# A change to a kernel

A Trainium2 kernel in Tile for eight cores. Each change is traced through the code before it is run; then its result is given, and at the end why.

## The inputs

From the reference program:

~~~python
D_MODEL = 1024
BATCH = 1
SEQ = 256
DEPTH = 2
GRID_W = 64
HEAD_DIM = 64
QUERY_BLOCK = 128
ROPE_THETA = 500000.0
ROPE_FRACTION = 4
LN_EPS = 1e-5
NA_HEADS = 4
NA_ROWS = 8
NA_COLS = 16
DIFF_HEADS = 4
DIFF_QK_DIM = 32
DIFF_V_DIM = 2 * DIFF_QK_DIM
POOL_WINDOWS = (2, 4, 8, 16)
POOL_GROUP = 64
POOL_WIDTH = len(POOL_WINDOWS) * POOL_GROUP
DIL_HEADS = 4
DIL_PATTERNS = ((128, 1), (512, 4), (2048, 16))
N_BRANCHES = 4
BRANCH_WIDTH = 256
COLS_NA = 3 * NA_HEADS * HEAD_DIM
COLS_DIFF = 2 * DIFF_HEADS * 2 * DIFF_QK_DIM + DIFF_HEADS * DIFF_V_DIM
COLS_POOL = POOL_WIDTH
COLS_DIL = len(DIL_PATTERNS) * 3 * DIL_HEADS * HEAD_DIM
COLS_GATE = N_BRANCHES * D_MODEL
IN_SPLITS = (COLS_NA, COLS_NA + COLS_DIFF, COLS_NA + COLS_DIFF + COLS_POOL,
             COLS_NA + COLS_DIFF + COLS_POOL + COLS_DIL)
IN_COLS = IN_SPLITS[-1] + COLS_GATE
N_GROUPS = 4
EXPERTS_PER_GROUP = 8
N_EXPERTS = N_GROUPS * EXPERTS_PER_GROUP
TOP_K = 2
D_EXPERT = 512
MOE_BLOCK = 128
def setup_float32(seed: int = 0) -> dict:
    key = jax.random.key(0)
    ks = jax.random.split(key, 23)
    def nrm(k, shape, scale):
        return jax.random.normal(k, shape, jnp.float32) * scale
    L = DEPTH
    return {
        'x': nrm(ks[0], (BATCH, SEQ, D_MODEL), 1.0),
        'emb_ln_g': 1.0 + nrm(ks[1], (D_MODEL,), 0.02),
        'emb_ln_b': nrm(ks[2], (D_MODEL,), 0.02),
        'w_in': nrm(ks[3], (L, D_MODEL, IN_COLS), D_MODEL ** -0.5),
        'b_gate': nrm(ks[4], (L, COLS_GATE), 0.02),
        'na_rpb': nrm(ks[5], (L, NA_HEADS, 2 * NA_ROWS - 1, 2 * NA_COLS - 1), 0.1),
        'diff_lam': nrm(ks[6], (L, 4, DIFF_QK_DIM), 0.1),
        'diff_subln_g': 1.0 + nrm(ks[7], (L, DIFF_V_DIM), 0.02),
        'pool_w': nrm(ks[8], (L, len(POOL_WINDOWS), POOL_GROUP, POOL_GROUP), POOL_GROUP ** -0.5),
        'pool_scale': 1.0 + nrm(ks[9], (L, POOL_WIDTH), 0.02),
        'w_branch': nrm(ks[10], (L, N_BRANCHES, BRANCH_WIDTH, D_MODEL), BETA * BRANCH_WIDTH ** -0.5),
        'w_out': nrm(ks[11], (L, D_MODEL, D_MODEL), BETA * D_MODEL ** -0.5),
        'ln1_g': 1.0 + nrm(ks[12], (L, D_MODEL), 0.02),
        'ln1_b': nrm(ks[13], (L, D_MODEL), 0.02),
        'router_group_w': nrm(ks[14], (L, D_MODEL, N_GROUPS), D_MODEL ** -0.5),
        'router_group_b': nrm(ks[15], (L, N_GROUPS), 0.01),
        'router_expert_w': nrm(ks[16], (L, D_MODEL, N_EXPERTS), D_MODEL ** -0.5),
        'router_expert_b': nrm(ks[17], (L, N_EXPERTS), 0.01),
        'expert_w_gate': nrm(ks[18], (L, N_EXPERTS, D_MODEL, D_EXPERT), D_MODEL ** -0.5),
        'expert_w_up': nrm(ks[19], (L, N_EXPERTS, D_MODEL, D_EXPERT), BETA * D_MODEL ** -0.5),
        'expert_w_down': nrm(ks[20], (L, N_EXPERTS, D_EXPERT, D_MODEL), BETA * D_EXPERT ** -0.5),
        'ln2_g': 1.0 + nrm(ks[21], (L, D_MODEL), 0.02),
        'ln2_b': nrm(ks[22], (L, D_MODEL), 0.02),
    }
def setup_float32(seed=0):
    import zlib
    import numpy as np
    out = dict(_drawn_inputs(seed))
    spreads = {}
    factors = {'b_gate': 8.0,
     'na_rpb': 25.1,
     'diff_lam': 8.0,
     'diff_subln_g': 29.196,
     'pool_scale': 26.596,
     'router_group_b': 47.977,
     'router_expert_b': 31.385}
    for name, (base, spread) in spreads.items():
        noise = np.random.default_rng([zlib.crc32(name.encode()), seed]).standard_normal(out[name].shape)
        drawn = base * np.exp(spread * noise) if base else spread * noise
        out[name] = jnp.asarray(drawn.astype(out[name].dtype))
    for name, factor in factors.items():
        out[name] = (out[name] * factor).astype(out[name].dtype)
    return out
def setup_inputs():
    return {k: jnp.asarray(v).astype(jnp.bfloat16) for k, v in setup_float32(0).items()}
~~~

## The kernel

This version passes the check below. Parts that the changes do not touch are left out, as marked.

~~~python
import math
import numpy as np
import ml_dtypes
from concourse import mybir
import concourse.bass as bass
BF = mybir.dt.bfloat16
F32 = mybir.dt.float32
ACT = mybir.ActivationFunctionType
OP = mybir.AluOpType
AX = mybir.AxisListType
RG = [list(range(8))]
ALPHA2 = 2.0 * (4.0 ** 0.25)
EPS = 1e-5
NEG = -1e30
L = 2
CAP = 64
ENG = (mybir.EngineType.PE, mybir.EngineType.Activation, mybir.EngineType.DVE)
SLOTS = (2, 0, 1)
QUARTERS = ((0, 0, 512), (0, 512, 512), (1, 0, 512), (1, 512, 256), (1, 768, 256))
def input_shard_spec():
    all8 = ("core_a", "core_b", "hbm")
    head = ("core_b", "hbm")
# ... lines 23 to 39 left out
CF = dict(nbig=(130, 1), t=(131, 1), omt=(132, 1),
          eps=(133, 1), colT=(134, 2), colO=(136, 1), teps=(157, 2), nomt=(159, 1), c123=(160, 3), scale=(144, 3), nscale=(147, 3), mhalf=(150, 1), epsp=(151, 4))
NF = 163
def _lam_init(l):
    return 0.8 - 0.6 * math.exp(-0.3 * l)
def _consts():
# ... lines 46 to 49 left out
    def put(arr, tab, c, name, val):
        o, n = tab[name]
        arr[c, :val.shape[0], o:o + n] = val.reshape(val.shape[0], n)
    eye = np.eye(128, dtype=np.float32)
    tok = np.arange(256)
    def rope_rows(dim, rot, scale_pos):
        half = rot // 2
        inv = np.exp(np.arange(half, dtype=np.float64) * (-2.0 * math.log(500000.0) / rot))
        ang = scale_pos.astype(np.float64)[:, None] * inv[None, :]
        cs, sn = np.cos(ang).T, np.sin(ang).T
        C = np.ones((dim, 256)); S = np.zeros((dim, 256)); partner = np.arange(dim)
        C[:half] = cs; C[half:rot] = cs
        S[:half] = -sn; S[half:rot] = sn
        partner[:half] = np.arange(half) + half
        partner[half:rot] = np.arange(half)
        return C, S, partner
    for c in range(8):
# ... lines 67 to 75 left out
        for slot in range(3):
# ... lines 77 to 80 left out
            else:
                c1, s1, p1 = rope_rows(32, 8, tok)
                C = np.zeros((64, 256)); S = np.zeros((64, 256))
# ... lines 84 to 102 left out
        if t == 0:
# ... lines 104 to 106 left out
            mask[2][(d % 16) != 0] = NEG
        else:
            col = tok % 64
            st = np.clip(col - 8, 0, 48)
# ... lines 111 to 117 left out
        PM = np.zeros((256, 256), np.float32)
# ... lines 119 to 125 left out
        put(b0, CB0, 0, "iota", np.tile(np.arange(64, dtype=np.float32), (128, 1)))
        pp = np.arange(128)
        one = np.ones((128, 1), np.float32)
        sc = np.float32(64 ** -0.5)
        sc = np.array([[sc, sc, sc] if t == 0 else [sc, 32 ** -0.5, 32 ** -0.5]], np.float32)
        put(cf, CF, c, "scale", one * sc)
        put(cf, CF, c, "nscale", -one * sc)
        put(cf, CF, c, "mhalf", one * -0.5)
        put(cf, CF, c, "epsp", one * np.array([[0, EPS, 0, 4 * EPS]], np.float32))
        put(cf, CF, c, "nbig", one * (NEG if t else 0.0))
        put(cf, CF, c, "t", one * t)
        put(cf, CF, c, "omt", one * (1 - t))
        low = (pp >= 64).astype(np.float32)[:, None]
        put(cf, CF, c, "teps", one * np.array([[t / 64.0, EPS if t else 1.0]], np.float32))
        put(cf, CF, c, "eps", np.where((low > 0) & (t == 1), EPS, 1.0).astype(np.float32))
        put(cf, CF, c, "colT", np.concatenate([low * t * (1 - _lam_init(l)) for l in range(L)], 1))
# ... lines 142 to 145 left out
def kernel(tc, ins, outs):
    nc = tc.nc
    out = outs[0]
    V, S, G, T = nc.vector, nc.scalar, nc.gpsimd, nc.tensor
# ... lines 150 to 157 left out
    with tc.sbuf_pool(name="c", bufs=1) as cp, tc.sbuf_pool(name="w", bufs=1) as wp, \
            tc.sbuf_pool(name="a", bufs=1) as ap_, tc.psum_pool(name="ps", bufs=1) as ps:
        nbank = [0]
        def pk(i, dt=F32):
            nbank[0] += 1
            return ps.tile([128, 512 if dt == F32 else 1024], dt, name=f"k{i}_{nbank[0]}", tag=f"k{i}", bufs=1)
        def warm(kb, n, w=512):
            t = pk(kb)
            for _ in range(n):
                T.matmul(t[:, 0:w], cst0[:, 0:128], cst0[:, 0:w], start=True, stop=True)
        cnt = [0]
        def sb(shape, dt, tag, bufs=1):
            cnt[0] += 1
            return ap_.tile(shape, dt, name=f"{tag}_{cnt[0]}", tag=tag, bufs=bufs)
        xt = cp.tile([128, 256], BF, name="xt")
        nc.sync.dma_start(out=xt[:], in_=bass.AP(ins["x"], 0, [[256, 4], [1024, 32], [1, 256]]))
        BLK = cp.tile([128, 128], F32, name="BLK")
        nc.scalar.dma_start(out=BLK[:], in_=d4[:, :])
        lng = cp.tile([128, 3, 2, 2, 256], BF, name="lng")
        for k, nm in enumerate(("emb_ln_g", "emb_ln_b")):
            nc.scalar.dma_start(out=lng[:, 0, 0, k], in_=bass.AP(ins[nm], 0, [[256, 4], [0, 32], [1, 256]]))
        cst0 = cp.tile([128, N0], BF, name="cst0s")
        nc.scalar.dma_start(out=cst0[:], in_=d0[:, :])
        pid = nc.sync.partition_id()
        tt_ = pid // 4
        cst3 = cp.tile([128, NF], F32, name="cst3s")
        nc.sync.dma_start(out=cst3[:], in_=d3[bass.ds(pid, 1)].rearrange("o p f -> (o p) f"))
        def F(name, i=0, n=None):
            o, w = CF[name]
            return cst3[:, o + i:o + i + (n or 1)]
        def B0(name):
            o, w = CB0[name]
            return cst0[:, o:o + w]
        paced, pending, window, queued = [], [], [4], []
        def wdma(out, in_):
            if pending:
                o, i = pending.pop(0)
                nc.sync.dma_start(out=o, in_=i)
            d = nc.sync.dma_start(out=out, in_=in_)
            if len(paced) >= window[0]:
                tc.add_manual_dep(d.ins, paced[-window[0]].ins.name,
                                  mybir.DependencyInfo(mybir.DependencyClass.Sync, mybir.DependencyReason.DATA),
                                  reason="pace")
            paced.append(d)
            return d
        w_in = ins["w_in"]
        def load_att(l, between=None):
            watt = wp.tile([128, 8, 640], BF, name=f"watt{l}", tag="watt", bufs=1)
            src = w_in[l].rearrange("(k p) c -> p k c", p=128)
            cols = []
            for slot in range(3):
                for i, base in enumerate((0, 256, 512)):
                    a = 1792 + 768 * slot + base
                    b = (0, 768, 768)[slot] + base
                    cols.append((a, b))
            pos = {0: 0, 3: 64, 1: 128, 4: 192, 6: 256, 7: 320, 2: 384, 5: 448, 8: 512}
            for i in (6, 7, 0, 3, 1, 4, 2, 5, 8):
                if i == 0 and between:
                    between()
                a, b = cols[i]
                off = nc.s_assert_within(pid * 64 + a + tt_ * (b - a - 256), 0, 8128, skip_runtime_bounds_check_because="index math")
                wdma(out=watt[:, :, pos[i]:pos[i] + 64], in_=src[:, :, bass.ds(off, 64)])
            off = nc.s_assert_within(pid * 64 + 1536 - tt_ * 256, 0, 8128, skip_runtime_bounds_check_because="index math")
            wdma(out=watt[:, :, 576:640], in_=src[:, :, bass.ds(off, 64)])
            return watt
        def within(x, hi):
            return nc.s_assert_within(x, 0, hi, skip_runtime_bounds_check_because="index math")
        n_lo = within(3 - 3 * tt_, 3)
        n_hi = within(2 - tt_, 3)
        goff = [within(7168 + pid * 256 - tt_ * 4096, 7936), within(6144 + pid * 256 - tt_ * 2048, 7936)]
        broff = [within(24 + pid * 2 - tt_ * 32, 30), within(16 + pid * 2 - tt_ * 16, 30)]
        def load_gate(l):
            wg = wp.tile([128, 8, 2, 256], BF, name=f"wgt{l}", tag="wgt", bufs=1)
            src = w_in[l].rearrange("(k p) c -> p k c", p=128)
            for half in range(2):
                for k2 in range(2):
                    wdma(out=wg[:, 4 * k2:4 * k2 + 4, half, :], in_=src[:, 4 * k2:4 * k2 + 4, bass.ds(goff[half], 256)])
            wb = wp.tile([128, 4, 256], BF, name=f"wbr{l}", tag="wbr", bufs=1)
            for half, n in ((0, n_lo), (1, n_hi)):
                wdma(out=wb[half * 64:half * 64 + 64],
                     in_=ins["w_branch"][l, bass.ds(n, 1)].rearrange("o (h p) d -> p (o h) d", p=64))
            wo = wp.tile([128, 2, 1024], BF, name=f"wo{l}", tag="wo", bufs=1)
            for k2 in range(2):
                wdma(out=wo[:, k2], in_=ins["w_out"][l, k2 * 128:k2 * 128 + 128, :])
            return wg, wb, wo
        def load_experts(l):
            for e in range(4):
                exps[l, e] = (wp.tile([128, 8, 512], BF, name=f"eg{l}{e}", tag="eg", bufs=4),
                              wp.tile([128, 8, 512], BF, name=f"eu{l}{e}", tag="eu", bufs=4),
                              wp.tile([128, 4, 1024], BF, name=f"ed{l}{e}", tag="ed", bufs=4))
            order = [(e, q, i) for e in range(4) for q in range(4) for i in (0, 1)]
            order += [(e, q, 2) for p in (0, 2) for q in range(4) for e in (p, p + 1)]
            for e, q, i in order:
                nm = ("expert_w_gate", "expert_w_up", "expert_w_down")[i]
                kk = 4 if i == 2 else 8
                src = ins[nm][l, e].rearrange("(k p) c -> p k c", p=128)
                s = slice(q * kk // 4, (q + 1) * kk // 4)
                queued.append((exps[l, e][i][:, s, :], src[:, s, :]))
        def feed(n, after=None):
            for k in range(n):
                o, i = queued.pop(0)
                d = wdma(o, i)
                if after is not None and k == 0:
                    tc.add_manual_dep(d.ins, after.ins.name,
                                      mybir.DependencyInfo(mybir.DependencyClass.Sync, mybir.DependencyReason.DATA),
                                      reason="pace")
        cst1 = cp.tile([128, N1], BF, name="cst1s")
        watt = [load_att(0, lambda: wdma(cst1[:], d1[bass.ds(pid, 1)].rearrange("o p f -> (o p) f"))), None]
        def B1(name):
            o, w = CB1[name]
            return cst1[:, o:o + w]
        rows = cp.tile([42, 128], BF, name="rows")
        G.memset(rows[:], 0.0)
        cst2 = cp.tile([128, N2], BF, name="cst2s")
        wdma(cst2[:], d2[bass.ds(pid, 1)].rearrange("o p f -> (o p) f"))
        def load_rows(start):
            for l in range(L):
                for half in range(2):
                    r0 = l * 4 + half * 2
                    start(out=rows[r0:r0 + 2, :], in_=ins["b_gate"][l].rearrange("(c p) -> c p", p=128)[bass.ds(broff[half], 2), :])
            start(out=rows[8:10, 64:128], in_=ins["diff_subln_g"][:, :])
            start(out=rows[10:26, :], in_=ins["ln1_g"].rearrange("l (k p) -> (l k) p", p=128))
            start(out=rows[26:42, :], in_=ins["ln1_b"].rearrange("l (k p) -> (l k) p", p=128))
        def B2(name):
            o, w = CB2[name]
            return cst2[:, o:o + w]
        ident = B0("ident")
        pid_t = nc.vector.partition_id()
        t4 = nc.s_assert_within(pid_t // 4 * 4, 0, 4, skip_runtime_bounds_check_because="index math")
        nab = cp.tile([128, 2, L, 256], BF, name="nab")
        dlam = cp.tile([128, L, 4, 32], BF, name="dlam")
        pwr = cp.tile([64, L, 64], BF, name="pwr")
        psr = cp.tile([64, L, 64], BF, name="psr")
        rw = cp.tile([128, L, 8, 36], BF, name="rw")
        rb = cp.tile([32, L, 36], BF, name="rb")
        def attn_params(l, start):
            for r in range(4):
                start(
                    out=nab[64 * (r % 2):64 * (r % 2) + 64, r // 2, l].rearrange("p (a b) -> p a b", a=4),
                    in_=bass.AP(ins["na_rpb"], l * 465 + (7 - r) * 31 - 48, [[1, 64], [31, 4], [1, 64]]))
            if l == 0:
                start(out=dlam[:], in_=bass.AP(ins["diff_lam"], 0, [[0, 128], [1, L * 128]]))
                start(out=pwr[:], in_=ins["pool_w"].rearrange("l o c e -> c (l o) e"))
                start(out=psr[:], in_=bass.AP(ins["pool_scale"], 0, [[0, 64], [1, L * 64]]))
        def mlp_params(l, start):
            start(out=rw[:, l, :, 0:4], in_=ins["router_group_w"][l].rearrange("(k p) c -> p k c", p=128))
            start(out=rw[:, l, :, 4:36], in_=ins["router_expert_w"][l].rearrange("(k p) c -> p k c", p=128))
            start(out=rb[:, l, 0:4], in_=bass.AP(ins["router_group_b"], l * 4, [[0, 32], [1, 4]]))
            start(out=rb[:, l, 4:36], in_=bass.AP(ins["router_expert_b"], l * 32, [[0, 32], [1, 32]]))
            for i, nm in enumerate(("ln1", "ln2")):
                for k, gb_ in enumerate("gb"):
                    start(out=lng[:, 1 + i, l, k], in_=bass.AP(ins[f"{nm}_{gb_}"], l * 1024, [[256, 4], [0, 32], [1, 256]]))
        def later(out, in_):
            pending.append((out, in_))
        exps = {}
        attn_params(0, nc.sync.dma_start)
        load_rows(later)
# ... lines 315 to 325 left out
        def derive():
            lt = cp.tile([128, 4, 32], F32, name="lt")
            dl4 = dlam[:].rearrange("p l (a b) d -> p (l a) b d", b=2)
            G.tensor_mul(lt[:], dl4[:, :, 0, :], dl4[:, :, 1, :])
            ls = cp.tile([128, 4], F32, name="ls")
            V.reduce_sum(ls[:], lt[:], axis=AX.X)
            le = cp.tile([128, 4], F32, name="le")
            S.activation(le[:], ls[:], ACT.Exp)
            coef = cp.tile([128, L, 5], F32, name="coef")
            G.memset(coef[:], 1.0)
            for l in range(L):
                lam = cp.tile([128, 1], F32, name=f"lam{l}")
# ... lines 338 to 341 left out
            pw = cp.tile([64, L, 64], BF, name="pw")
# ... lines 343 to 345 left out
        def derive_rows():
            pb = pk(4, BF)
            T.transpose(pb[:, 0:42], rows[:, :], ident[0:42, 0:42])
            gb = cp.tile([128, 8], F32, name="gb")
            V.tensor_scalar(gb[:], pb[:, 0:8], 0.5, None, OP.mult)
            gl = cp.tile([128, 32], F32, name="gl")
            V.tensor_copy(gl[:], pb[:, 10:42])
            gsub = cp.tile([128, 2], F32, name="gsub")
            V.tensor_mul(gsub[:], pb[:, 8:10], F("colT", 0, 2))
            V.tensor_scalar(gsub[:], gsub[:], F("colO"), None, OP.add)
            return gb, gl, gsub
        def router_tables(l):
            wf = sb([128, 8, 36], F32, "wf")
# ... lines 359 to 364 left out
            V.tensor_copy(bB[:], gl[:, 16 + l * 8:24 + l * 8].unsqueeze(2).broadcast_to([128, 8, 32]))
            pg = pk(6)
            for i in range(2):
                for kc in range(8):
                    T.matmul(pg[0:32, 0:36], B0("ONES")[:, 0:32], wh[:, i, kc, :], start=(i == 0 and kc == 0), stop=(i == 1 and kc == 7))
            for kc in range(8):
                T.matmul(pg[0:32, 64:100], bB[:, kc, :], rw[:, l, kc, :], start=(kc == 0), stop=(kc == 7))
            gs = sb([32, 2, 36], F32, "gs")
            V.tensor_copy(gs[:, 0], pg[0:32, 0:36])
            V.tensor_add(gs[:, 1], pg[0:32, 64:100], rb[:, l, :])
            return wh, gs
        def layer_norm(v, st, eps, i, li, kb, pre=None, mid=None, late=None):
            sq = sb([128, 256], F32, "sq")
            def square():
                S.activation(sq[:], v[:], ACT.Square, accum_out=st[:, 1:2])
            if pre:
                pre(st, square)
            else:
                square()
            pst = pk(kb)
            T.matmul(pst[:, 0:2], BLK[:], st[:, 0:2], start=True, stop=True)
            mv = sb([128, 4], F32, "mv", 2)
            if mid:
                mid()
            else:
                warm(6, 3, 256)
            V.tensor_add(mv[:, 0:2], pst[:, 0:2], F("epsp", 2 * eps, 2))
            V.scalar_tensor_tensor(mv[:, 2:3], mv[:, 0:1], mv[:, 0:1], mv[:, 1:2], OP.mult, OP.subtract, reverse1=True)
            G.tensor_tensor(mv[:, 3:4], mv[:, 2:3], F("mhalf"), OP.pow)
            x1 = sb([128, 256], F32, "x1")
            V.scalar_tensor_tensor(x1[:], v[:], mv[:, 0:1], lng[:, i, li, 0, :], OP.subtract, OP.mult)
            hb = sb([128, 256], BF, "hb", 2)
            last = V.scalar_tensor_tensor(hb[:], x1[:], mv[:, 3:4], lng[:, i, li, 1, :], OP.mult, OP.add)
            if late:
                late(mv)
            if i == 1 and li == 1:
                feed(5, last)
            def full():
                h32 = sb([128, 256], F32, "h32", 2)
                V.scalar_tensor_tensor(h32[:], x1[:], mv[:, 3:4], lng[:, i, li, 1, :], OP.mult, OP.add)
                return h32
            return hb, mv, full
        def exchange(dst, src, **kw):
            with tc.collective(replica_groups=RG, shared_outs=[dst], sems=1) as cc:
                inc = cc.remote_dma_broadcast_einops(dst, src, remote_sem=cc.sems[0], **kw)
                cc.wait_inc(cc.sems[0], inc, acquire=[dst])
        def gates_of(lg, sm, li):
            V.reduce_max(sm[:, 0:1], lg[:, 0:4], axis=AX.X)
            V.tensor_scalar(sm[:, 4:8], lg[:, 0:4], sm[:, 0:1], NEG, OP.is_lt, OP.mult)
# ... lines 414 to 420 left out
            eg4 = sb([32, 4], F32, "eg4")
            S.activation(eg4[:], lg[:, 0:4], ACT.Exp, bias=sm[:, 1:2], accum_out=sm[:, 2:3])
            S.activation(ee[:], em[:], ACT.Exp, bias=sm[:, 16:17])
            V.reciprocal(sm[:, 18:19], sm[:, 2:3])
            eg = sb([32, 32], F32, "egm")
            V.scalar_tensor_tensor(eg[:], em[:], sm[:, 9:10], ee[:], OP.is_ge, OP.mult, accum_out=sm[:, 17:18])
            gg = sb([32, 32], F32, "gg", 2)
            V.reciprocal(sm[:, 19:20], sm[:, 17:18])
            last = V.tensor_scalar(gg[:], eg[:], sm[:, 19:20], sm[:, 18:19], OP.mult, OP.mult)
            if li == 1:
                feed(len(queued), last)
            return gg
        def gather_hT(hb):
            tp = pk(6, BF)
            for cc_ in range(2):
                T.transpose(tp[:, cc_ * 128:cc_ * 128 + 128], hb[:, cc_ * 128:cc_ * 128 + 128], ident)
            hTl = sb([128, 256], BF, "hTl", 2)
            V.tensor_copy(hTl[:], tp[:, 0:256])
            hT = sb([128, 8, 256], BF, "hall")
            exchange(hT[:], hTl[:], repeat="R p f -> S p R f")
            return hT
        def reduce_tokens(part, h32, tag, fill=None):
# ... lines 443 to 445 left out
            if fill:
                fill()
            pv = pk(5)
            sel = B0("selT").rearrange("p (u m) -> p u m", u=2)
            for u in range(2):
# ... lines 451 to 457 left out
        with tc.manual_schedule(engines={mybir.EngineType.PE, mybir.EngineType.Activation, mybir.EngineType.DVE, mybir.EngineType.SP}):
# ... lines 459 to 464 left out
            for l in range(L):
                W = watt[l]
                wg, wb, wo = gates_w[l]
                def mov(kc):
                    j, c2 = kc // 2, kc % 2
                    return hT[:, :, c2 * 128 + j * 32:c2 * 128 + j * 32 + 32]
                mk = B2("mask").rearrange("p (s n) -> p s n", s=3)
                sS = [pk(0), pk(1), pk(2)]
                def masks():
                    for sl in range(3):
                        T.matmul(sS[sl][:], ident, mk[:, sl, :], start=True, stop=False)
                    for q in range(2):
                        T.matmul(sS[0][:, q * 256:q * 256 + 256], B2("identb"), nab[:, q, l, :], start=False, stop=False)
                if l > 0:
                    masks()
                    warm(3, 6)
                else:
                    warm(3, 8)
                hTv = sb([128, 4, 2, 256], BF, "xs")
                for c2 in range(2):
                    V.tensor_copy(
                        hTv[:, :, c2, :].rearrange("p j (r w) -> p j r w", r=8),
                        hT[:, :, c2 * 128:c2 * 128 + 128].rearrange("p r (j w) -> p j r w", j=4))
                p12, p3, pr, pvv = pk(4), pk(5), pk(7), pk(6)
                raw = sb([128, 768], BF, "raw")
                qa = sb([128, 2, 256], BF, "qa")
# ... lines 491 to 497 left out
                def two(x):
                    return x.unsqueeze(1).broadcast_to([128, 2, 256])
                def project(blk, dst):
                    for kc in range(8):
                        T.matmul(dst, W[:, kc, blk * 128:blk * 128 + 128], mov(kc), start=(kc == 0), stop=(kc == 7))
                def values(t2):
                    for kc in range(8):
                        T.matmul(pvv[:, t2 * 256:t2 * 256 + 256], hTv[:, kc // 2, kc % 2, t2 * 128:t2 * 128 + 128],
                                 W[:, kc, 384:640], start=(kc == 0), stop=(kc == 7))
                project(2, p3[:, 0:256])
                S.copy(raw[:, 512:768], p3[:, 0:256])
                project(0, p12[:, 0:256])
                T.matmul(p3[:, 256:512], B1("P3"), raw[:, 512:768], start=True, stop=True)
                V.tensor_mul(qa3[:], raw[:, 512:768], B1("C3"))
                V.tensor_mul(qb3[:], p3[:, 256:512], B1("S3"))
# ... lines 513 to 527 left out
                def score(sl, q):
                    d = sS[sl][:, q * 256:q * 256 + 256]
                    if sl < 2:
                        pr_ = slice(64 * sl, 64 * sl + 64)
                        T.matmul(d, qk12[pr_, 0, q * 128:q * 128 + 128], qk12[pr_, 1, :], start=False, stop=(q == 1))
                    else:
                        T.matmul(d, qk3[0:64, q * 128:q * 128 + 128], k3s[:], start=False, stop=(q == 1))
                for q in range(2):
                    score(2, q)
# ... lines 537 to 542 left out
                E = sb([128, 2, 3, 256], BF, "E")
# ... lines 544 to 551 left out
                dd = sb([128, 2, 3], F32, "dd")
                ds_ = sb([128, 2], F32, "ds")
                dlt = sb([64, 256], BF, "dlt")
                for sl in SLOTS:
                    V.reduce_max(mx[:, :, sl], sS[sl][:].rearrange("p (q n) -> p q n", q=2), axis=AX.X)
                    V.tensor_scalar(nb[:, :, sl], mx[:, :, sl], F("nscale", sl), None, OP.mult)
                    for q in range(2):
                        S.activation(E[:, q, sl, :], sS[sl][:, q * 256:q * 256 + 256], ACT.Exp, bias=nb[:, q, sl:sl + 1],
                                     scale=F("scale", sl), accum_out=den[:, q, sl:sl + 1])
                V.tensor_reduce(nbm[:], nb[:], op=OP.min, axis=AX.X)
                V.tensor_sub(dd[:], nb[:], nbm[:].unsqueeze(2).broadcast_to([128, 2, 3]))
                S.activation(ex[:].rearrange("p q s -> p (q s)"), dd[:].rearrange("p q s -> p (q s)"), ACT.Exp, scale=F("nomt"))
                V.tensor_copy(dlt[:], sh[0:64, 256:512])
                if l == 0:
                    coef, pw = derive()
                pgs = [pk(5), pk(6)]
                def gate(half, ch):
                    for kc in range(8):
                        T.matmul(pgs[half][:, ch * 256:ch * 256 + 256], wg[:, kc, half, ch * 128:ch * 128 + 128], mov(kc), start=(kc == 0), stop=(kc == 7))
                po = pk(3)
                pts = {}
                def flip(sl, kb):
                    tp = pk(kb, BF)
                    for q in range(2):
                        for kc in range(2):
                            T.transpose(tp[:, kc * 256 + q * 128:kc * 256 + q * 128 + 128], E[:, q, sl, kc * 128:kc * 128 + 128], ident)
                    pt = sb([128, 2, 256], BF, "pt", 3)
                    if sl != SLOTS[2]:
                        V.tensor_copy(pt[:].rearrange("p a n -> p (a n)"), tp[:, 0:512])
                    else:
                        S.copy(pt[:, 0, :], tp[:, 0:256])
                        V.tensor_copy(pt[:, 1, :], tp[:, 256:512])
                    pts[sl] = pt
                def attend(sl):
                    for q in range(2):
                        for kc in range(2):
                            T.matmul(po[:, q * 256 + sl * 64:q * 256 + sl * 64 + 64], pts[sl][:, kc, q * 128:q * 128 + 128],
                                     vv[:, kc, sl, :], start=(sl == SLOTS[0] and q == 0 and kc == 0), stop=(sl == SLOTS[2] and kc == 1 and q == 1))
                gate(0, 0)
                gate(0, 1)
                pl_ = pk(4)
                plo = sb([128, 2, 64], F32, "plo")
                for q in range(2):
                    T.matmul(pl_[:, q * 64:q * 64 + 64], dlt[:, q * 128:q * 128 + 128], pw[:, l, :], start=True, stop=True)
                S.copy(plo[:].rearrange("p q d -> p (q d)"), pl_[:, 0:128])
                flip(SLOTS[0], 7)
                gate(1, 0)
# ... lines 599 to 616 left out
                osq = sb([128, 2, 64], F32, "osq")
                ms = sb([128, 2, 2], F32, "ms")
                yt2 = sb([128, 2, 2, 64], BF, "yt2")
                for q in range(2):
                    S.activation(oA[:, q], p4[:, q, 0, :], ACT.Copy, scale=ww[:, q, 0:1])
                for q in range(2):
                    V.scalar_tensor_tensor(oB[:, q], p4[:, q, 2, :], ww[:, q, 4:5], plo[:, q], OP.mult, OP.add)
                for q in range(2):
                    V.scalar_tensor_tensor(oB[:, q], p4[:, q, 1, :], ww[:, q, 3:4], oB[:, q], OP.mult, OP.add)
                for q in range(2):
                    V.scalar_tensor_tensor(osq[:, q], oB[:, q], 1.0, oB[:, q], OP.mult, OP.mult, accum_out=ms[:, q, 0:1])
                V.tensor_scalar(ms[:, :, 1], ms[:, :, 0], F("teps", 0), F("teps", 1), OP.mult, OP.add)
                G.tensor_tensor(ms[:, :, 0], ms[:, :, 1], F("mhalf").broadcast_to([128, 2]), OP.pow)
                for q in range(2):
                    V.scalar_tensor_tensor(oA[:, q], p4[:, q, 1, :], ww[:, q, 1:2], oA[:, q], OP.mult, OP.add)
                for q in range(2):
                    V.scalar_tensor_tensor(yt2[:, q, 0, :], p4[:, q, 2, :], ww[:, q, 2:3], oA[:, q], OP.mult, OP.add)
                if l == 0:
                    gb, gl, gsub = derive_rows()
                V.tensor_mul(yt2[:, :, 1, :], oB[:], ms[:, :, 0:1].broadcast_to([128, 2, 64]))
                warm(7, 10 if l else 6)
                tp = pk(4, BF)
                for q in range(2):
                    T.transpose(tp[:, q * 128:q * 128 + 128], yt2[:, q].rearrange("p h d -> p (h d)"), ident)
                yT = sb([128, 256], BF, "yT", 2)
                V.tensor_scalar(yT[:], tp[:, 0:256], gsub[:, l:l + 1], None, OP.mult)
                warm(7, 10)
                yall = sb([128, 8, 256], BF, "ye")
                exchange(yall[:], yT[:], repeat="R p f -> S p R f")
                th = sb([128, 2, 512], BF, "th")
                for half in range(2):
                    for ch in range(2):
                        S.activation(th[:, half, ch * 256:ch * 256 + 256], pgs[half][:, ch * 256:ch * 256 + 256], ACT.Tanh,
                                     bias=gb[:, l * 4 + half * 2 + ch:l * 4 + half * 2 + ch + 1], scale=0.5)
                V.tensor_scalar(th[:], th[:], 1.0, None, OP.add)
                pj = [pk(0), pk(1)]
                ymine = sb([128, 2, 3, 256], BF, "E")[:].rearrange("p a b n -> p (a b) n")[:, 0:4, :]
                for h in (0, 2):
                    V.tensor_copy(ymine[:, h:h + 2], yall[:, bass.ds(t4 + h, 2), :])
                for ch in range(2):
                    for h in range(4):
                        for half in range(2):
                            hs = slice(half * 64, half * 64 + 64)
                            T.matmul(pj[half][:, ch * 256:ch * 256 + 256], wb[hs, h, ch * 128:ch * 128 + 128], ymine[hs, h, :],
                                     start=(h == 0), stop=(h == 3))
                mg = sb([128, 2, 512], BF, "mg")
                pjb = sb([128, 512], BF, "pjb")
                mrg = sb([128, 2, 256], BF, "mrg")
                for ch in range(2):
                    cs = slice(ch * 256, ch * 256 + 256)
                    S.copy(pjb[:, cs], pj[1][:, cs])
                    V.tensor_mul(mg[:, 0, cs], th[:, 0, cs], pj[0][:, cs])
                    V.tensor_mul(mg[:, 1, cs], th[:, 1, cs], pjb[:, cs])
                    V.tensor_add(mrg[:, ch].rearrange("p (u r w) -> p r u w", u=2, r=8),
                                 mg[:, 0, cs].rearrange("p (r u w) -> p r u w", r=8, u=2),
                                 mg[:, 1, cs].rearrange("p (r u w) -> p r u w", r=8, u=2))
                warm(5, 2)
                mixp = sb([128, 2, 1024], BF, "yp")
                px4 = [pk(i) for i in (2, 3, 7, 4, 6)]
                for ch in range(2):
                    for q, (u, o, w) in enumerate(QUARTERS):
                        T.matmul(px4[q][:, 0:w], mrg[:, ch, u * 128:u * 128 + 128], wo[:, ch, o:o + w], start=(ch == 0), stop=(ch == 1))
                for q, (u, o, w) in enumerate(QUARTERS):
                    last = (V.tensor_copy if q in (1, 4) else S.copy)(mixp[:, u, o:o + w], px4[q][:, 0:w])
                if l == 1:
                    feed(4, last)
                tabs = []
                v, st = reduce_tokens(mixp, h32, "yr", fill=lambda: (warm(1, 5), tabs.append(router_tables(l))))
                wh, gs = tabs[0]
                vh = sb([128, 2, 256], BF, "vh")
                tpv = [pk(0, BF), pk(3, BF)]
                vT = sb([128, 4, 128], BF, "vT")
                pl = pk(1)
                lg = sb([32, 36], F32, "lg")
                sm = sb([32, 32], F32, "sm", 2)
                def turn(i):
                    for c2 in range(2):
                        T.transpose(tpv[i][:, c2 * 128:c2 * 128 + 128], vh[:, i, c2 * 128:c2 * 128 + 128], ident)
                    S.copy(vT[:, 2 * i:2 * i + 2].rearrange("p a n -> p (a n)"), tpv[i][:, 0:256])
                def split(st_, sq_):
                    V.tensor_copy(vh[:, 0], v[:])
                    V.tensor_sub(vh[:, 1], v[:], vh[:, 0])
                    sq_()
                    turn(0)
                def logits():
                    turn(1)
                    for k in range(24):
                        iv, iw, kc = ((0, 0), (0, 1), (1, 0))[k // 8] + (k % 8,)
                        j, c2 = kc // 2, kc % 2
                        T.matmul(pl[0:32, 0:36], vT[:, iv * 2 + c2, j * 32:j * 32 + 32], wh[:, iw, kc, :], start=(k == 0), stop=(k == 23))
                def lg12(mv):
                    V.scalar_tensor_tensor(lg[:], gs[:, 0], mv[0:32, 0:1], pl[0:32, 0:36], OP.mult, OP.subtract)
                    V.scalar_tensor_tensor(lg[:], lg[:], mv[0:32, 3:4], gs[:, 1], OP.mult, OP.add)
# ... lines 710 to 721 left out
                grf = gr_f
                warm(6, 12)
                mk8 = sb([128, 8], BF, "mk8")
                V.tensor_scalar(mk8[:], grf, 0.0, None, OP.is_gt)
                pc = pk(2)
                T.matmul(pc[:, 0:8], B0("U"), mk8[:], start=True, stop=False)
                T.matmul(pc[:, 4:8], B0("ONES"), mk8[:, 0:4], start=False, stop=True)
                T.matmul(pc[:, 8:12], B0("ONES"), mk8[:, 0:4], start=True, stop=False)
                T.matmul(pc[:, 8:12], B0("ONES"), mk8[:, 4:8], start=False, stop=True)
                yp = sb([128, 2, 1024], BF, "yp")
                grb = grf.unsqueeze(2).broadcast_to([128, 8, 64])
                over = []
                pob = sb([128, 8], F32, "pob")
                def routed(p):
# ... lines 736 to 738 left out
                    for u in range(2):
                        V.scalar_tensor_tensor(sel[:, u].rearrange("p (e s) -> p e s", s=64),
                                               (pc if first else pob)[:, u * 4:u * 4 + 4].unsqueeze(2).broadcast_to([128, 4, 64]), 512.0 - 64 * p,
                                               B0("iota").unsqueeze(1).broadcast_to([128, 4, 64]), OP.add, OP.is_equal)
                    (G if first else V).tensor_mul(gsel[:].rearrange("p u (e s) -> p (u e) s", s=64),
                                                   sel[:].rearrange("p u (e s) -> p (u e) s", s=64), grb)
                    xs = sb([128, 8, 256], BF, "xs")
                    for k2 in range(4):
                        px = pk((3, 4, 5, 7)[k2])
                        for i in range(2):
                            for u in range(2):
                                T.matmul(px[:, i * 256:i * 256 + 256], hall[:, k2, u, i * 128:i * 128 + 128], sel[:, u, :],
                                         start=(u == 0), stop=(u == 1))
                        (S.copy if k2 % 2 == 0 else V.tensor_copy)(xs[:, 2 * k2:2 * k2 + 2, :].rearrange("p a n -> p (a n)"), px[:])
                    if first:
                        V.tensor_copy(pob[:], pc[:, 0:8])
                        cnt_ = sb([1, 1], F32, "cnt")
                        cni = sb([1, 1], mybir.dt.int32, "cni", 2)
                        V.reduce_max(cnt_[:], pc[0:1, 8:12], axis=AX.X)
                        V.tensor_copy(cni[:], cnt_[:])
                        over.append(cni)
                    def up(e):
                        eg_, eu_, ed_ = exps[l, e]
                        pgu = pk(e)
                        for kc in range(8):
                            for i, wt in enumerate((eg_, eu_)):
                                for m in range(4):
                                    T.matmul(pgu[:, i * 256 + m * 64:i * 256 + m * 64 + 64], wt[:, kc, m * 128:m * 128 + 128],
                                             xs[:, kc, e * 64:e * 64 + 64], start=(kc == 0 and i == 0 and m == 0),
                                             stop=(kc == 7 and i == 1 and m == 3), skip_group_check=True)
                        tg = sb([128, 256], F32, "tg", 2)
                        S.activation(tg[:], pgu[:, 0:256], ACT.Tanh, scale=0.5)
                        p1 = sb([128, 256], F32, "p1", 2)
                        V.scalar_tensor_tensor(p1[:], tg[:], 1.0, pgu[:, 0:256], OP.add, OP.mult)
                        hh = sb([128, 4, 64], BF, "hh", 4)
                        V.tensor_mul(hh[:].rearrange("p a n -> p (a n)"), p1[:], pgu[:, 256:512])
                        return hh
                    ye = sb([128, 2, 1024], BF, "ye")
                    def down(pr2, hx):
                        for hf in range(2):
                            py = pk(4 + hf + 2 * pr2)
                            for m in range(4):
                                for i in range(2):
                                    T.matmul(py[64 * i:64 * i + 64, :], hx[i][:, m, :], exps[l, 2 * pr2 + i][2][:, m, hf * 512:hf * 512 + 512],
                                             start=(m == 0), stop=(m == 3), tile_position=(0, 64 * i))
                            (S.copy if hf == pr2 else V.tensor_copy)(ye[:, pr2, hf * 512:hf * 512 + 512], py[:])
                    hx = [up(0), up(1), up(2)]
                    tp = pk(6, BF)
                    for pr2 in range(2):
                        for u in range(2):
                            T.transpose(tp[:, (pr2 * 2 + u) * 128:(pr2 * 2 + u) * 128 + 128], gsel[:, u, pr2 * 128:pr2 * 128 + 128], ident)
                    gsT = sb([128, 2, 2, 128], BF, "gsT")
                    S.copy(gsT[:].rearrange("p a b n -> p (a b n)"), tp[:, 0:512])
                    hx.append(up(3))
                    down(0, hx[0:2])
                    down(1, hx[2:4])
                    for q, (u, o, w) in enumerate(QUARTERS):
                        px = pk(q)
                        for pr2 in range(2):
                            T.matmul(px[:, 0:w], gsT[:, pr2, u, :], ye[:, pr2, o:o + w], start=(pr2 == 0), stop=(pr2 == 1))
                        d = yp[:, u, o:o + w]
                        if first:
                            (V.tensor_copy if q in (1, 4) else S.copy)(d, px[:, 0:w])
                        else:
                            V.tensor_add(d, d, px[:, 0:w])
                routed(0)
                most = nc.values_load(over[0][0:1, 0:1], engines=ENG, min_val=0, max_val=256,
                                      skip_runtime_bounds_check_because="a count of 256 tokens")
                with tc.If(most > CAP):
                    for p in range(1, 4):
                        routed(p)
                v, st = reduce_tokens(yp, h32, "yr", fill=lambda: warm(7, 3, 256))
                hb, mv, full = layer_norm(v, st, 1, 2, l, 4)
                if l + 1 < L:
                    hT = gather_hT(hb)
                    h32 = full()
            fin = sb([128, 4, 2, 256], BF, "hall")
            exchange(fin[:].rearrange("p j u c -> p (j u c)"), hb[:], repeat="R (w t) c -> S (R t) (w c)", sizes=dict(w=8))
            for u in range(2):
                nc.sync.dma_start(out=bass.AP(out, u * 16 * 1024, [[32 * 1024, 8], [1024, 16], [256, 4], [1, 256]]), in_=fin[:, :, u, :])
~~~

## The check

Each version is built for the chip and then run in the instruction-level simulator with its race detector on. The run must end, and the outputs must be finite and agree with the reference within bounds. A version can fail by a data race, a semaphore race, a deadlock, NaN or inf, wrong values, a read of memory that it has not written, or a refusal by the build. The simulator fills memory that was never written with NaN and refuses most reads of bytes that still belong to an earlier tile. Tile gives a tile its slot at its first write; tiles of one tag take their slots in the order in which the code first writes them, while other ready work may be reordered; a deadlock over slots is found when the kernel is built. The race detector takes semaphore waits and drains, with what follows from them, as order. Queue order serves between TensorE's matmuls and transposes, except in the row-tile case below; on another engine it does not order a compute instruction's write after an earlier compute instruction's read, whatever the distance. It also counts as data races, when nothing orders them, two engines on one PSUM bank and 32-partition quadrant, reads included; two matmuls from different row tiles of one tiling mode into one bank and quadrant; and two Pool instructions in which different Q7 cores both read or both write the same 16 partitions, the cores being counted from each operand's start partition. A wait on an engine's compute instruction covers its earlier compute instructions. Most reads of SBUF or PSUM bytes last written under another tensor's name are refused, padding included.

## Change 1, to the kernel above

~~~diff
--- before.py
+++ after.py
@@ -229,16 +229,19 @@
         def load_gate(l):
             wg = wp.tile([128, 8, 2, 256], BF, name=f"wgt{l}", tag="wgt", bufs=1)
             src = w_in[l].rearrange("(k p) c -> p k c", p=128)
+            np_ = 1 if l == 0 else 2
             for half in range(2):
-                for k2 in range(2):
-                    wdma(out=wg[:, 4 * k2:4 * k2 + 4, half, :], in_=src[:, 4 * k2:4 * k2 + 4, bass.ds(goff[half], 256)])
+                for k2 in range(np_):
+                    ks = slice(8 // np_ * k2, 8 // np_ * (k2 + 1))
+                    wdma(out=wg[:, ks, half, :], in_=src[:, ks, bass.ds(goff[half], 256)])
             wb = wp.tile([128, 4, 256], BF, name=f"wbr{l}", tag="wbr", bufs=1)
             for half, n in ((0, n_lo), (1, n_hi)):
                 wdma(out=wb[half * 64:half * 64 + 64],
                      in_=ins["w_branch"][l, bass.ds(n, 1)].rearrange("o (h p) d -> p (o h) d", p=64))
             wo = wp.tile([128, 2, 1024], BF, name=f"wo{l}", tag="wo", bufs=1)
-            for k2 in range(2):
-                wdma(out=wo[:, k2], in_=ins["w_out"][l, k2 * 128:k2 * 128 + 128, :])
+            for k2 in range(np_):
+                ks = slice(2 // np_ * k2, 2 // np_ * (k2 + 1))
+                wdma(out=wo[:, ks], in_=ins["w_out"][l].rearrange("(k p) d -> p k d", p=128)[:, ks, :])
             return wg, wb, wo
         def load_experts(l):
             for e in range(4):
@@ -271,10 +274,9 @@
         cst2 = cp.tile([128, N2], BF, name="cst2s")
         wdma(cst2[:], d2[bass.ds(pid, 1)].rearrange("o p f -> (o p) f"))
         def load_rows(start):
-            for l in range(L):
-                for half in range(2):
-                    r0 = l * 4 + half * 2
-                    start(out=rows[r0:r0 + 2, :], in_=ins["b_gate"][l].rearrange("(c p) -> c p", p=128)[bass.ds(broff[half], 2), :])
+            for half in range(2):
+                start(out=rows[half * 4:half * 4 + 4, :],
+                      in_=ins["b_gate"].rearrange("l (c p) -> l c p", p=128)[:, bass.ds(broff[half], 2), :])
             start(out=rows[8:10, 64:128], in_=ins["diff_subln_g"][:, :])
             start(out=rows[10:26, :], in_=ins["ln1_g"].rearrange("l (k p) -> (l k) p", p=128))
             start(out=rows[26:42, :], in_=ins["ln1_b"].rearrange("l (k p) -> (l k) p", p=128))
@@ -386,8 +388,10 @@
             mv = sb([128, 4], F32, "mv", 2)
             if mid:
                 mid()
-            else:
+            elif i == 0:
                 warm(6, 3, 256)
+            elif li + 1 < L:
+                warm(6, 4)
             V.tensor_add(mv[:, 0:2], pst[:, 0:2], F("epsp", 2 * eps, 2))
             V.scalar_tensor_tensor(mv[:, 2:3], mv[:, 0:1], mv[:, 0:1], mv[:, 1:2], OP.mult, OP.subtract, reverse1=True)
             G.tensor_tensor(mv[:, 3:4], mv[:, 2:3], F("mhalf"), OP.pow)
@@ -647,7 +651,7 @@
                 for half in range(2):
                     for ch in range(2):
                         S.activation(th[:, half, ch * 256:ch * 256 + 256], pgs[half][:, ch * 256:ch * 256 + 256], ACT.Tanh,
-                                     bias=gb[:, l * 4 + half * 2 + ch:l * 4 + half * 2 + ch + 1], scale=0.5)
+                                     bias=gb[:, half * 4 + l * 2 + ch:half * 4 + l * 2 + ch + 1], scale=0.5)
                 V.tensor_scalar(th[:], th[:], 1.0, None, OP.add)
                 pj = [pk(0), pk(1)]
                 ymine = sb([128, 2, 3, 256], BF, "E")[:].rearrange("p a b n -> p (a b) n")[:, 0:4, :]
@@ -774,14 +778,18 @@
                         V.tensor_mul(hh[:].rearrange("p a n -> p (a n)"), p1[:], pgu[:, 256:512])
                         return hh
                     ye = sb([128, 2, 1024], BF, "ye")
-                    def down(pr2, hx):
-                        for hf in range(2):
-                            py = pk(4 + hf + 2 * pr2)
-                            for m in range(4):
+                    def down(pr2, hx, ms, last):
+                        for m in ms:
+                            for hf in range(2):
                                 for i in range(2):
-                                    T.matmul(py[64 * i:64 * i + 64, :], hx[i][:, m, :], exps[l, 2 * pr2 + i][2][:, m, hf * 512:hf * 512 + 512],
+                                    T.matmul(py[pr2][hf][64 * i:64 * i + 64, :], hx[i][:, m, :], exps[l, 2 * pr2 + i][2][:, m, hf * 512:hf * 512 + 512],
                                              start=(m == 0), stop=(m == 3), tile_position=(0, 64 * i))
-                            (S.copy if hf == pr2 else V.tensor_copy)(ye[:, pr2, hf * 512:hf * 512 + 512], py[:])
+                        if last:
+                            for hf in range(2):
+                                (S.copy if hf == pr2 else V.tensor_copy)(ye[:, pr2, hf * 512:hf * 512 + 512], py[pr2][hf][:])
+                    def combine(pr2):
+                        for q, (u, o, w) in enumerate(QUARTERS):
+                            T.matmul(px5[q][:, 0:w], gsT[:, pr2, u, :], ye[:, pr2, o:o + w], start=(pr2 == 0), stop=(pr2 == 1))
                     hx = [up(0), up(1), up(2)]
                     tp = pk(6, BF)
                     for pr2 in range(2):
@@ -790,17 +798,19 @@
                     gsT = sb([128, 2, 2, 128], BF, "gsT")
                     S.copy(gsT[:].rearrange("p a b n -> p (a b n)"), tp[:, 0:512])
                     hx.append(up(3))
-                    down(0, hx[0:2])
-                    down(1, hx[2:4])
+                    py = [[pk(4), pk(5)], [pk(6), pk(7)]]
+                    down(0, hx[0:2], range(4), True)
+                    down(1, hx[2:4], range(2), False)
+                    px5 = [pk(q) for q in range(5)]
+                    combine(0)
+                    down(1, hx[2:4], range(2, 4), True)
+                    combine(1)
                     for q, (u, o, w) in enumerate(QUARTERS):
-                        px = pk(q)
-                        for pr2 in range(2):
-                            T.matmul(px[:, 0:w], gsT[:, pr2, u, :], ye[:, pr2, o:o + w], start=(pr2 == 0), stop=(pr2 == 1))
                         d = yp[:, u, o:o + w]
                         if first:
-                            (V.tensor_copy if q in (1, 4) else S.copy)(d, px[:, 0:w])
+                            (V.tensor_copy if q in (1, 4) else S.copy)(d, px5[q][:, 0:w])
                         else:
-                            V.tensor_add(d, d, px[:, 0:w])
+                            V.tensor_add(d, d, px5[q][:, 0:w])
                 routed(0)
                 most = nc.values_load(over[0][0:1, 0:1], engines=ENG, min_val=0, max_val=256,
                                       skip_runtime_bounds_check_because="a count of 256 tokens")
~~~

### Trace

1. Hunks in order.
 - load_gate: for l=0, one DMA per half of wg and one for wo instead of two; l=1 stays split. Tags wgt, wo; pending and paced counts shift.
 - load_rows: two b_gate DMAs of four rows instead of four of two; rows 0..7 are permuted.
 - layer_norm: the else warm becomes i==0, or warm(6, 4) when li+1 < L, or nothing; bank k6.
 - Tanh bias: column index in gb changes.
 - down: m is outermost, the tiles py are passed through a closure, and the copies come under last. combine is new.
 - The calls: py takes k4..k7, px5 takes k0..k4; down(1) is cut in two around combine(0).

2. load_gate, l=0: np_=1, so k2=0 only and ks=slice(0,8). `wg[:, ks, half, :]` is [128,8,256]; src[:, 0:8, ds] is [128,8,256]. Both halves together cover 8×2×256, the whole tile. For l=1, np_=2 gives slices 0:4 and 4:8, as before. For wo, l=0 gives slice(0,2): [128,2,1024] against `rearrange("(k p) d -> p k d", p=128)[:, 0:2, :]`, where row k*128+p goes to partition p, block k. The old DMA sent rows k2*128.. to wo[:, k2], the same placement. l=1 gives [128,1,1024] on both sides. No byte is left unwritten, and none is written twice.

3. Does the smaller number of wdma calls leave a pending load unissued before its reader? Each wdma pops one pending entry. load_rows(later) queues 2+3 = 5 entries instead of 4+3 = 7; load_gate(0) makes 2+2+1 = 5 calls instead of 4+2+2 = 8. Thus one more entry of the later kind is carried past it. The entries of load_rows are queued first on the printed lines, directly after attn_params(0), whose start is nc.sync.dma_start. If the only calls between were load_gate(0)'s, all five row entries would still be popped. The remaining order sits in left-out lines 315 to 325. The expert load queues 32 + 16 = 48 pieces per layer, each a further pop when fed, and layer 0's experts must be fed before its routed(0) reads them. Whether mlp_params(0) clears early enough is not visible; the printed lines show no reader that gets ahead. The concern stays unproven rather than found.

4. Pacing: `paced[-window[0]]` names an earlier DMA always, so the new edges only point backward. Fewer entries cannot put a cycle among the DMAs by themselves.

5. b_gate rows. Per l, 4096 columns give c = 32 blocks of 128; `[:, bass.ds(broff[half], 2), :]` has broff at most 30, so 30+2 = 32 stays in bounds. The source is [2,2,128] and the destination `rows[half*4:half*4+4, :]` is [4,128]: 512 elements each. Is the rank mismatch legal? The xt load pairs [128,256] with `[[256, 4], [1024, 32], [1, 256]]`, and the lng load does likewise, so the same DMA entry point accepts a split leading dimension. The destination's partition dimension is plain dim 0 and the split is on the DRAM side, which is what the Trainium skill's DMA engine page asks for when a partition walk is blocked. Source order is l, then c, so row half*4 + l*2 + c holds block c of half in layer l. Rows 0:4 and 4:8 tile 0..7; rows 8 on are unchanged.

6. Reader: gb = 0.5 × pb[:, 0:8], column r from row r. The bias column is half*4 + l*2 + ch. First: half 0, l 0, ch 0 gives 0. Middle: half 0, l 1, ch 1 gives 3. Last: half 1, l 1, ch 1 gives 7. Each agrees with step 5. The other readers, 8:10 and 10:42, did not move.

7. Warm. The second norm is layer_norm(v, st, 1, 2, l, 4), i=2. At l=0, warm(6, 4) writes k6 with w=512 from cst0, the default width already used by warm(3, 8). At l=1, 1+1 < 2 is false and nothing is written. No reader of the warm tile exists, so dropping it removes no data. Its slot k6 was last py[1][0], which is copied to ye before yp is made.

8. down's order. For m=0: (hf0,i0), (hf0,i1), (hf1,i0), (hf1,i1), all start; m=3 stops all four. Do the two i groups in one bank clear one another? Outputs are partitions 0..63 and 64..127, different quadrants. The skill's PSUM page says first_mm clears the bank on the quadrants written, so they stay separate. Tile positions are (0,0) and (0,64): column tiles, K=128, no differing row tiles.

9. The cut in down(1). m=0,1 go to banks 6 and 7; combine(0) then writes banks 0..4 with start; m=2,3 add into 6 and 7 with start false. The clears of banks 0..4 cannot reach 6 or 7. In combine, five groups sit in five banks, each opened at pr2=0 and closed at pr2=1, with no start between. Widths 512, 512, 512, 256, 256 fit one bank each.

10. Is k4 used twice at once? py[0][0] and px5[4] share tag k4, bufs=1. The order of first writes is py[0][0] in down(0), px5[4] in combine(0). Between them, `if last` copies py[0][0] by S.copy (hf 0 == pr2 0) and py[0][1] by V. combine(0) q=4 needs that S.copy released, and S.copy needs down(0), earlier on PE. No cycle. The other early bank users: px of the xs stage in 3, 4, 5, 7 were copied out; tp in k6 is read by S.copy into gsT before down(1) first writes k6; pgu in 0..3 is read by up(e)'s tanh and V operations, all needed by hx, which precedes combine(0). px5's tile() calls themselves take no slot.

11. ye: combine(0) reads only ye[:, 0], both halves written by down(0)'s copies; combine(1) reads ye[:, 1], written after the last down(1). gsT is written before either. py, px5 and gsT are locals of routed, py bound before down is called, px5 and gsT before combine is called. `ms` and `last` are parameters and disturb no outer name.

12. Evacuation: q=0,2,3 by S and 1,4 by V, from distinct banks, after combine(1). For p>0, V.tensor_add has one PSUM input. Values equal the old sum in the same pr2 order.

13. Weighing. No fault is met on printed lines. The riskiest new access is combine(0)'s write of px5[4] in bank 4, closed by the copies of `if last` in down(0), which Tile must see released. A residue is the shifted pending queue through unseen lines. The forecast is that it passes.

Verdict before the run: it passes the check (chance of passing: 86 in 100).

### Result

The version passed the check.

## Why change 1 passed

A near version read memory that it had not written, or went out of bounds:

~~~text
concourse.bass_interp.WorkerFailure: Worker process crashed during simulation: 1 (exit code 1), 2 (exit code 1), 3 (exit code 1), 4 (exit code 1), 5 (exit code 1), 6 (exit code 1), 7 (exit code 1), 8 (exit code 1)
Worker 1 raised ValueError: rows_132: access pattern [[256, 2], [1, 256]] at element offset 0, with 2-byte elements, spans bytes [0, 512) of each partition, counted from the tensor's first byte there, but the tensor's bytes there are [0, 256). On trn2 a run past the end does not wrap into the next partition: it lands on whatever is allocated after the tensor in the same one. Keep the access inside the tensor, or allocate one tensor that covers the whole range
[cut]
~~~

From that version to this one:

~~~diff
--- before.py
+++ after.py
@@ -276,5 +276,5 @@
         def load_rows(start):
             for half in range(2):
-                start(out=rows[half * 4:half * 4 + 4, :].rearrange("(l c) p -> l c p", l=L),
+                start(out=rows[half * 4:half * 4 + 4, :],
                       in_=ins["b_gate"].rearrange("l (c p) -> l c p", p=128)[:, bass.ds(broff[half], 2), :])
             start(out=rows[8:10, 64:128], in_=ins["diff_subln_g"][:, :])
~~~

The near version broke at the merged `b_gate` load. The rule, stated in general by the Trainium skill's DMA page and by the message for a run past the tensor's end, is that an SBUF operand reaches partitions through dim 0 only; a later dim runs along the same partition.

The near version wrote `rows[half * 4:half * 4 + 4, :].rearrange("(l c) p -> l c p", l=L)`. Its dim 0 steps two rows of 128 elements, hence `[256, 2]`. The `c` and `p` dims fold into `[1, 256]`, which is 512 bytes in a partition where `rows` has 256. The message names exactly that span, [0, 512) against [0, 256).

The passing line `start(out=rows[half * 4:half * 4 + 4, :],` keeps four partitions in plain dim 0 with 128 elements each. The (l, c) split stays in the DRAM operand, `[:, bass.ds(broff[half], 2), :]`, so both sides hold 512 elements.

The load also permutes the rows: block c of layer l and half lands in row half * 4 + l * 2 + c. The Tanh bias follows with `gb[:, half * 4 + l * 2 + ch:half * 4 + l * 2 + ch + 1]`, and `derive_rows` turns row r into column r. Rows 8 to 41 do not move. No run with the old bias index is shown.

On a chip. No chip run of this version is shown, and a pass in the simulator leaves that open.

The trace in hindsight. The forecast was right. Step 5 decided the place where the near version failed: "The destination's partition dimension is plain dim 0 and the split is on the DRAM side". Step 6 closed the matching reader with columns 0, 3 and 7, which recount correctly. 

Step 3 rested on left-out lines and left the shifted pending queue open; the passing run settles that every load reached its reader in the simulator. The rank mismatch that step 5 asked about is settled as accepted too.

To carry over. When DMAs into neighbouring partitions are merged, check that the SBUF operand walks partitions in dim 0 alone with the split left on the DRAM side, and that each reader's index follows the new row order.
